# A change to a kernel

A Trainium2 kernel in Tile. Each change is traced through the code before it is run; then its result is given, and at the end why.

## The inputs

From the reference program:

~~~python
D_MODEL = 2048
BATCH = 1
SEQ = 256
DEPTH = 1
CHUNK = 64
POOL_WINDOWS = (2, 4, 8, 16)
POOL_WIDTH = D_MODEL // 2
POOL_GROUP = POOL_WIDTH // len(POOL_WINDOWS)
RET_HEADS = 8
RET_QK_DIM = 128
RET_V_DIM = 256
RET_QK_WIDTH = RET_HEADS * RET_QK_DIM
RET_V_WIDTH = RET_HEADS * RET_V_DIM
D_FF = 5632
CONV_WIDTH = 3
ROPE_BASE = 10000.0
RMS_EPS = 1e-6
GN_EPS = 1e-5
IN_SPLITS = (POOL_WIDTH, RET_QK_WIDTH, RET_QK_WIDTH, RET_V_WIDTH, RET_V_WIDTH, D_MODEL, D_MODEL)
IN_WIDTH = POOL_WIDTH + 2 * RET_QK_WIDTH + 2 * RET_V_WIDTH + 2 * D_MODEL
kernel_name = "hybrid_pool_retention_convglu_block"
_drawn_inputs = setup_inputs
def setup_inputs(seed: int = 0) -> dict:
    key = jax.random.key(seed)
    ks = jax.random.split(key, 16)
    f32 = jnp.float32
    def w(k, shape, fan_in):
        return jax.random.normal(k, shape, f32) * (fan_in ** -0.5)
    def gain(k, shape):
        return 1.0 + 0.02 * jax.random.normal(k, shape, f32)
    return {
        "x": jax.random.normal(ks[0], (BATCH, SEQ, D_MODEL), f32),
        "norm_mix": gain(ks[1], (DEPTH, D_MODEL)),
        "w_in": w(ks[2], (DEPTH, D_MODEL, IN_WIDTH), D_MODEL),
        "w_pool_group": w(ks[3], (DEPTH, len(POOL_WINDOWS), POOL_GROUP, POOL_GROUP), POOL_GROUP),
        "pool_scale": gain(ks[4], (DEPTH, POOL_WIDTH)),
        "w_pool_proj": w(ks[5], (DEPTH, POOL_WIDTH, D_MODEL), POOL_WIDTH),
        "ret_gn_gain": gain(ks[6], (DEPTH, RET_V_WIDTH)),
        "w_ret_proj": w(ks[7], (DEPTH, RET_V_WIDTH, D_MODEL), RET_V_WIDTH),
        "w_out": w(ks[8], (DEPTH, D_MODEL, D_MODEL), D_MODEL),
        "norm_ffn": gain(ks[9], (DEPTH, D_MODEL)),
        "w_up": w(ks[10], (DEPTH, D_MODEL, 2 * D_FF), D_MODEL),
        "conv_w": w(ks[11], (DEPTH, CONV_WIDTH, D_FF), CONV_WIDTH),
        "conv_b": 0.02 * jax.random.normal(ks[12], (DEPTH, D_FF), f32),
        "w_down": w(ks[13], (DEPTH, D_FF, D_MODEL), D_FF),
        "norm_final": gain(ks[14], (D_MODEL,)),
    }
def setup_inputs(seed=0):
    import zlib
    import numpy as np
    out = dict(_drawn_inputs(seed))
    spreads = {}
    factors = {'norm_mix': 3.345,
     'pool_scale': 22.078,
     'ret_gn_gain': 26.801,
     'norm_ffn': 13.707,
     'conv_b': 20.036,
     'norm_final': 7.745}
    for name, (base, spread) in spreads.items():
        noise = np.random.default_rng([zlib.crc32(name.encode()), seed]).standard_normal(out[name].shape)
        drawn = base * np.exp(spread * noise) if base else spread * noise
        out[name] = __import__('jax').numpy.asarray(drawn.astype(out[name].dtype))
    for name, factor in factors.items():
        out[name] = (out[name] * factor).astype(out[name].dtype)
    return out
~~~

## The kernel

This version passes the check below.

~~~python
from collections import deque
from contextlib import ExitStack
import concourse.bass as bass
import concourse.tile as tile
from concourse import mybir
from concourse._compat import with_exitstack
F32 = mybir.dt.float32
F32R = mybir.dt.float32r
BF16 = mybir.dt.bfloat16
I32 = mybir.dt.int32
AF = mybir.ActivationFunctionType
ALU = mybir.AluOpType
PSUM = bass.MemoryType.PSUM
P = 128
D = 2048
T = 256
TB = 2
KT = D // P
NB = 512
HEADS = 8
DV = 256
FF = 5632
NFF = FF // P
CHUNK = 64
WINDOWS = (2, 4, 8, 16)
RMS_EPS = 1e-6
GN_EPS = 1e-5
UNIT = 2048
WARM = 10
C_NFFN = 0
C_GN = 16
C_PSC = 32
C_CONVW = 40
C_CONVB = C_CONVW + 3 * NFF
C_END = C_CONVB + NFF
@with_exitstack
def tile_block(ctx: ExitStack, tc: tile.TileContext, ins, out):
    nc = tc.nc
    pe, act, dve, sp = nc.tensor, nc.scalar, nc.vector, nc.sync
    const = ctx.enter_context(tc.tile_pool(name="const", bufs=1))
    units = ctx.enter_context(tc.tile_pool(name="units", bufs=17))
    wraw = ctx.enter_context(tc.tile_pool(name="wraw", bufs=3))
    wsplit = ctx.enter_context(tc.tile_pool(name="wsplit", bufs=3))
    tmp = ctx.enter_context(tc.tile_pool(name="tmp", bufs=7))
    small = ctx.enter_context(tc.tile_pool(name="small", bufs=2))
    acc = ctx.enter_context(tc.tile_pool(name="acc", bufs=2, space=PSUM))
    aux = ctx.enter_context(tc.tile_pool(name="aux", bufs=4, space=PSUM))
    counter = [0]
    def nm(base):
        counter[0] += 1
        return f"{base}_{counter[0]}"
    def unit(dt=F32):
        return units.tile([P, UNIT], dt, tag="u", name=nm("u"))
    def t2k(n=512, dt=F32):
        return tmp.tile([P, n], dt, tag="t2k", name=nm("t"), padded_shape=[P, 512])
    def acc_pair():
        a = acc.tile([P, 2 * NB], F32, tag="acc", name=nm("acc"))
        return [a[:, i * NB : (i + 1) * NB] for i in range(2)]
    def aux_tile():
        return aux.tile([P, NB], F32, tag="aux", name=nm("aux"))
    def plain(ap):
        return ap.bitcast(F32)
    def split(hi, lo, src):
        act.activation(hi, src, AF.Copy)
        dve.tensor_tensor(lo, src, plain(hi), ALU.subtract)
    def split_scaled(hi, lo, src, scale):
        act.activation(hi, src, AF.Copy, scale=scale)
        dve.scalar_tensor_tensor(lo, src, scale, plain(hi), ALU.mult, ALU.subtract)
    def mm3(o, ah, al, bh, bl, start, stop):
        pe.matmul(o, ah, bh, start=start, stop=False)
        pe.matmul(o, ah, bl, start=False, stop=False)
        pe.matmul(o, al, bh, start=False, stop=stop)
    def load_split(src):
        raw = wraw.tile([P, 2048], F32, tag="raw", name=nm("raw"))
        sp.dma_start(raw, src)
        got = []
        for h in range(2):
            r = raw[:, h * 1024 : (h + 1) * 1024]
            hi = wsplit.tile([P, 1024], F32R, tag="hi", name=nm("hi"))
            lo = wsplit.tile([P, 1024], F32R, tag="lo", name=nm("lo"))
            split(hi, lo, r)
            got.append((hi, lo))
        return got
    def rsqrt(v, n):
        y = small.tile([P, n], F32, tag=f"rs_y{n}", name=nm("y"))
        q = small.tile([P, n], F32, tag=f"rs_q{n}", name=nm("q"))
        yi, vi = y.bitcast(I32), v.bitcast(I32)
        dve.tensor_scalar(yi, vi, 1, None, ALU.logical_shift_right)
        dve.tensor_scalar(yi, yi, -1.0, float(0x5F3759DF), ALU.mult, ALU.add)
        for _ in range(3):
            dve.tensor_tensor(q, y, y, ALU.mult)
            dve.tensor_tensor(q, q, v, ALU.mult)
            dve.tensor_scalar(q, q, -0.5, 1.5, ALU.mult, ALU.add)
            dve.tensor_tensor(y, y, q, ALU.mult)
        return y
    side = deque()
    def tick():
        if side:
            side.popleft()()
    def flush():
        while side:
            side.popleft()()
    front = const.tile([P, KT + T], F32, tag="front", name="front")
    nmix = front[:, :KT]
    xt = [unit() for _ in range(2)]
    NB_P, NB_Q, NB_K, NB_V, NB_GR, NB_SP, NB_SR = 0, 2, 4, 6, 10, 14, 18
    raws = {0: wraw.tile([P, 2048], F32, tag="raw", name=nm("raw"))}
    pieces = ((0, 1), (1, 1)) + tuple((k, 2) for k in range(2, KT, 2))
    def x_piece(k, n):
        return front[:, KT:] if k == 0 else xt[k // 8][:, (k % 8) * T : (k % 8 + n) * T]
    def w_piece(k, n):
        return raws[k // 4][:, k % 4 * NB : (k % 4 + n) * NB]
    def load_x(k, n):
        if k == 0:
            return sp.dma_start(front, ins["xt"][:, : KT + T])
        return sp.dma_start(x_piece(k, n), ins["xt"][:, KT + k * T : KT + (k + n) * T])
    def load_w(k, n, eng):
        return eng.dma_start(w_piece(k, n), ins["w_in"][NB_Q * 4 + k // 4][:, k % 4 * NB : (k % 4 + n) * NB])
    for k, n in pieces[:3]:
        tc.keep_in_program_order(load_x(k, n))
        tc.keep_in_program_order(load_w(k, n, sp if k else act))
    warm = const.tile([P, NB], BF16, tag="warm", name="warm")
    dve.memset(warm, 0.0)
    warm_a = small.tile([P, 1], F32, tag="warm_a", name="warm_a", bufs=1)
    act.activation(warm_a, warm[:, :1], AF.Copy)
    warm_ps = aux_tile()
    for _ in range(WARM):
        pe.matmul(warm_ps, warm[:, :P], warm, start=True, stop=True)
    uh = [unit(F32R) for _ in range(2)]
    ul = [unit(F32R) for _ in range(2)]
    def kview(pair, kt):
        return pair[kt // 8][:, (kt % 8) * T : (kt % 8 + 1) * T]
    first = {}
    for k0, n in pieces:
        g, at = divmod(k0, 4)
        if k0 > 2:
            if at == 0:
                raws[g] = wraw.tile([P, 2048], F32, tag="raw", name=nm("raw"))
            load_x(k0, n)
            load_w(k0, n, sp)
        x2, w2 = x_piece(k0, n), w_piece(k0, n)
        for j in range(n):
            k = k0 + j
            split_scaled(kview(uh, k), kview(ul, k), x2[:, j * T : (j + 1) * T], nmix[:, k : k + 1])
        if at % 2 == 0:
            hi = wsplit.tile([P, 1024], F32R, tag="hi", name=nm("hi"))
            lo = wsplit.tile([P, 1024], F32R, tag="lo", name=nm("lo"))
            first[g, at // 2] = (hi, lo)
        for j in range(n):
            o = slice((at + j) % 2 * NB, ((at + j) % 2 + 1) * NB)
            split(hi[:, o], lo[:, o], w2[:, j * NB : (j + 1) * NB])
    trig = const.tile([P, 2 * TB * 64], F32, tag="trig", name="trig")
    ident = const.tile([P, P], F32, tag="ident", name="ident")
    vecs = const.tile([P, C_END], F32, tag="vecs", name="vecs")
    ssq1 = small.tile([P, TB, 4], F32, tag="ssq1", name="ssq1", bufs=1)
    trig_r = const.tile([P, 2 * TB * 64], F32, tag="trig_r", name="trig_r")
    r1 = []
    def vec(c):
        return vecs[:, c : c + 1]
    ones = const.tile([P, P], F32, tag="ones", name="ones")
    dve.memset(ones, 1.0)
    def rms(ssq):
        v = small.tile([P, TB], F32, tag="rmsv", name=nm("v"))
        dve.tensor_scalar(v, ssq, 1.0 / D, RMS_EPS, ALU.mult, ALU.add)
        return rsqrt(v, TB)
    def x_squares(tb):
        xs = unit()
        sp.dma_start(xs, ins["x"][tb])
        for c in range(4):
            junk = t2k()
            act.activation(junk, xs[:, c * NB : (c + 1) * NB], AF.Square, accum_out=ssq1[:, tb, c : c + 1])
    def x_rms():
        sp.dma_start(trig, ins["trig"])
        sp.dma_start(ident, ins["ident"])
        sp.dma_start(vecs, ins["vecs"])
        ss = small.tile([P, TB], F32, tag="ss", name="ss1")
        dve.tensor_reduce(ss, ssq1, mybir.AxisListType.X, ALU.add)
        r1.append(rms(ss))
        for tb in range(TB):
            t = slice(tb * 128, (tb + 1) * 128)
            dve.tensor_scalar(trig_r[:, t], trig[:, t], r1[0][:, tb : tb + 1], None, ALU.mult)
    def product(src, start, nk, lhs_h, lhs_l, ready=None, bank=None):
        ps = [bank() for _ in range(TB)] if bank else acc_pair()
        for g in range(nk // 4):
            halves = [ready[g, 0], ready[g, 1]] if ready else load_split(src[start + g])
            for hf, (wh, wl) in enumerate(halves):
                for j in range(2):
                    kt = g * 4 + hf * 2 + j
                    s = slice(j * NB, (j + 1) * NB)
                    for tb in range(TB):
                        ah = lhs_h(kt)[:, tb * P : (tb + 1) * P]
                        al = lhs_l(kt)[:, tb * P : (tb + 1) * P]
                        mm3(ps[tb], ah, al, wh[:, s], wl[:, s], kt == 0, kt == nk - 1)
            tick()
        return ps
    def z_block(nb, ready=None, bank=None):
        return product(ins["w_in"], nb * 4, KT, lambda k: kview(uh, k), lambda k: kview(ul, k), ready, bank)
    def rotary_block(nb, qk, base, late=False, ready=None, bank=None):
        def rotate(tb, ps):
            cos = trig_r[:, tb * 128 : tb * 128 + 64].unsqueeze(1).unsqueeze(1).broadcast_to([P, 4, 2, 64])
            sin = trig_r[:, tb * 128 + 64 : tb * 128 + 128].unsqueeze(1).unsqueeze(1).broadcast_to([P, 4, 2, 64])
            v = ps.rearrange("p (h s d) -> p h s d", h=4, s=2)
            a, b, r = t2k(), t2k(), t2k()
            av, bv, rv = (x.rearrange("p (h s d) -> p h s d", h=4, s=2) for x in (a, b, r))
            dve.tensor_tensor(av, v, cos, ALU.mult)
            dve.tensor_tensor(bv, v, sin, ALU.mult)
            dve.tensor_tensor(rv[:, :, 0, :], av[:, :, 0, :], bv[:, :, 1, :], ALU.subtract)
            dve.tensor_tensor(rv[:, :, 1, :], av[:, :, 1, :], bv[:, :, 0, :], ALU.add)
            return r
        def rotate_both():
            rs = [rotate(tb, ps) for tb, ps in enumerate(pss)]
            def turn():
                pts = [aux_tile() for _ in range(TB)]
                for pt, r in zip(pts, rs):
                    for i in range(4):
                        pe.transpose(pt[:, i * P : (i + 1) * P], r[:, i * P : (i + 1) * P], ident)
                for tb, pt in enumerate(pts):
                    dst = [
                        x.rearrange("p (h t) -> p h t", t=T)[:, base : base + 4, tb * P : (tb + 1) * P] for x in qk
                    ]
                    split(dst[0], dst[1], pt.rearrange("p (h t) -> p h t", t=P))
            side.append(turn)
        pss = z_block(nb, ready, bank)
        if late:
            side.append(rotate_both)
        else:
            rotate_both()
    def scaled_split_block(nb, hi, lo, col):
        for tb, ps in enumerate(z_block(nb)):
            s = slice(tb * 1024 + col, tb * 1024 + col + NB)
            split_scaled(hi[:, s], lo[:, s], ps, r1[0][:, tb : tb + 1])
    def gate_block(nb, dst, width, col, func):
        for tb, ps in enumerate(z_block(nb)):
            s = slice(tb * width + col, tb * width + col + NB)
            act.activation(dst[:, s], ps, func, scale=r1[0][:, tb : tb + 1])
    ret_h = [unit(F32R) for _ in range(2)]
    ret_l = [unit(F32R) for _ in range(2)]
    def retention(half, qk, vh, vl):
        dec = unit()
        sp.dma_start(dec[:, : 4 * 384], ins["decay"][:, half * 4 * 384 : (half + 1) * 4 * 384])
        o_all = unit()
        mv = small.tile([P, 8, 2], F32, tag="mv", name=nm("mv"))
        scores = {}
        def score(hd):
            q3 = [x[:, hd * T : (hd + 1) * T] for x in qk]
            k3 = [x[:, (4 + hd) * T : (5 + hd) * T] for x in qk]
            ps = aux_tile()
            mm3(ps[:, :T], k3[0][:, :P], k3[1][:, :P], q3[0], q3[1], True, True)
            mm3(ps[:, T : T + P], k3[0][:, P:], k3[1][:, P:], q3[0][:, P:], q3[1][:, P:], True, True)
            s = t2k(384, F32)
            sh = t2k(384, F32R)
            sl = t2k(384, F32R)
            dve.tensor_tensor(s, ps[:, :384], dec[:, hd * 384 : (hd + 1) * 384], ALU.mult)
            split(sh, sl, s)
            scores[hd] = (sh, sl)
        def output(hd):
            sh, sl = scores.pop(hd)
            po = aux_tile()
            v0 = slice(hd * DV, (hd + 1) * DV)
            v1 = slice(1024 + hd * DV, 1024 + (hd + 1) * DV)
            mm3(po[:, :DV], sh[:, :P], sl[:, :P], vh[:, v0], vl[:, v0], True, True)
            mm3(po[:, DV:], sh[:, P : 2 * P], sl[:, P : 2 * P], vh[:, v0], vl[:, v0], True, False)
            mm3(po[:, DV:], sh[:, 2 * P :], sl[:, 2 * P :], vh[:, v1], vl[:, v1], False, True)
            for tb in range(TB):
                st = small.tile([P, 6], F32, tag="st", name=nm("st"))
                dve.bn_stats(st, po[:, tb * DV : (tb + 1) * DV])
                dve.bn_aggr(mv[:, hd * 2 + tb, :], st)
            ov = o_all.rearrange("p (b h e) -> p b h e", b=TB, h=4)
            act.activation(ov[:, :, hd, :], po.rearrange("p (b e) -> p b e", b=TB), AF.Copy)
        side.append(lambda: score(0))
        for hd in range(1, 4):
            side.append(lambda hd=hd: (score(hd), output(hd - 1)))
        side.append(lambda: output(3))
        return o_all, mv
    def group_norm(half, o_all, mv, sg):
        got = []
        def scale():
            var = small.tile([P, 8], F32, tag="var", name=nm("var"))
            dve.tensor_scalar(var, mv[:, :, 1], GN_EPS, None, ALU.add)
            got.append(rsqrt(var, 8))
        def apply(hd):
            rg = got[0]
            for tb in range(TB):
                i = hd * 2 + tb
                s = slice(tb * 1024 + hd * DV, tb * 1024 + (hd + 1) * DV)
                dve.tensor_scalar(o_all[:, s], o_all[:, s], mv[:, i, 0:1], rg[:, i : i + 1], ALU.subtract, ALU.mult)
                dve.tensor_tensor(o_all[:, s], o_all[:, s], sg[:, s], ALU.mult)
        def turn(heads):
            pts = [aux_tile() for _ in heads]
            for pt, hd in zip(pts, heads):
                for c in range(2):
                    for tb in range(TB):
                        ct = hd * 2 + c
                        pe.transpose(
                            pt[:, c * T + tb * P : c * T + (tb + 1) * P],
                            o_all[:, tb * 1024 + ct * P : tb * 1024 + (ct + 1) * P],
                            ident,
                        )
            for pt, hd in zip(pts, heads):
                for c in range(2):
                    ct = half * 8 + hd * 2 + c
                    split_scaled(kview(ret_h, ct), kview(ret_l, ct), pt[:, c * T : (c + 1) * T], vec(C_GN + ct))
        side.append(lambda: (scale(), apply(0)))
        side.append(lambda: apply(1))
        side.append(lambda: apply(2))
        side.append(lambda: (turn((0, 1)), apply(3)))
        side.append(lambda: None)
        side.append(lambda: turn((2, 3)))
    for _ in range(KT // 4 + 2):
        side.append(lambda: None)
    side.append(lambda: x_squares(0))
    side.append(lambda: x_squares(1))
    side.append(x_rms)
    for half in range(2):
        qk = [unit(F32R), unit(F32R)]
        if half == 0:
            rotary_block(NB_Q, qk, 0, late=True, ready=first, bank=aux_tile)
            rotary_block(NB_K, qk, 4, late=True)
        else:
            rotary_block(NB_Q + half, qk, 0)
            rotary_block(NB_K + half, qk, 4)
        vh, vl = unit(F32R), unit(F32R)
        for c in range(2):
            scaled_split_block(NB_V + 2 * half + c, vh, vl, c * NB)
        flush()
        o_all, mv = retention(half, qk, vh, vl)
        sg = unit()
        for c in range(2):
            gate_block(NB_GR + 2 * half + c, sg, 1024, c * NB, AF.Silu)
        flush()
        group_norm(half, o_all, mv, sg)
    ph, pl = unit(F32R), unit(F32R)
    for c in range(2):
        scaled_split_block(NB_P + c, ph, pl, c * NB)
    flush()
    cnt = const.tile([P, 4, 16], F32, tag="cnt", name="cnt")
    sp.dma_start(cnt, ins["invcnt"])
    pm_raw = wraw.tile([P, 2048], F32, tag="raw", name="pm_raw")
    sp.dma_start(pm_raw[:, : 4 * 384], ins["poolmat"])
    pm = unit(F32R)
    act.activation(pm[:, : 4 * 384], pm_raw[:, : 4 * 384], AF.Copy)
    wg_raw = wraw.tile([P, 2048], F32, tag="raw", name="wg_raw")
    sp.dma_start(wg_raw, ins["w_pool_group"])
    wg_h, wg_l = unit(F32R), unit(F32R)
    split(wg_h, wg_l, wg_raw)
    mix_h, mix_l = unit(F32R), unit(F32R)
    pooled = {}
    def pool(g):
        m0 = pm[:, g * 384 : g * 384 + T]
        m1 = pm[:, g * 384 + T : (g + 1) * 384]
        ps = aux_tile()
        for c in range(2):
            ct = g * 2 + c
            for x in (ph, pl):
                pe.matmul(
                    ps[:, c * T : (c + 1) * T], x[:, ct * P : (ct + 1) * P], m0, start=x is ph, stop=False
                )
            for x in (ph, pl):
                pe.matmul(
                    ps[:, c * T + P : (c + 1) * T],
                    x[:, 1024 + ct * P : 1024 + (ct + 1) * P],
                    m1,
                    start=False,
                    stop=x is pl,
                )
        s = t2k()
        sv, pv = (x.rearrange("p (c t) -> p c t", c=2) for x in (s, ps))
        dve.tensor_scalar(s, ps, 1.0 / WINDOWS[g], None, ALU.mult)
        dve.tensor_tensor(sv[:, :, :16], pv[:, :, :16], cnt[:, g : g + 1, :].broadcast_to([P, 2, 16]), ALU.mult)
        pooled[g] = (t2k(512, F32R), t2k(512, F32R))
        split(pooled[g][0], pooled[g][1], s)
    def mix(g):
        xh, xl = pooled.pop(g)
        ps = aux_tile()
        for m in range(2):
            for k in range(2):
                w = slice((g * 2 + k) * T + m * P, (g * 2 + k) * T + (m + 1) * P)
                x = slice(k * T, (k + 1) * T)
                mm3(ps[:, m * T : (m + 1) * T], wg_h[:, w], wg_l[:, w], xh[:, x], xl[:, x], k == 0, k == 1)
        for m in range(2):
            dt = g * 2 + m
            split_scaled(
                mix_h[:, dt * T : (dt + 1) * T],
                mix_l[:, dt * T : (dt + 1) * T],
                ps[:, m * T : (m + 1) * T],
                vec(C_PSC + dt),
            )
    side.append(lambda: pool(0))
    for g in range(1, 4):
        side.append(lambda g=g: (pool(g), mix(g - 1)))
    side.append(lambda: mix(3))
    sgp = [unit(), unit()]
    sgr = [unit(), unit()]
    for base, dst in ((NB_SP, sgp), (NB_SR, sgr)):
        for nb in range(4):
            gate_block(base + nb, dst[nb // 2], 1024, (nb % 2) * NB, AF.Sigmoid)
    flush()
    mg_h = [unit(F32R) for _ in range(2)]
    mg_l = [unit(F32R) for _ in range(2)]
    for nb in range(4):
        psp = product(
            ins["w_pool_proj"],
            nb * 2,
            8,
            lambda k: mix_h[:, k * T : (k + 1) * T],
            lambda k: mix_l[:, k * T : (k + 1) * T],
        )
        cols = [slice(tb * 1024 + (nb % 2) * NB, tb * 1024 + (nb % 2 + 1) * NB) for tb in range(TB)]
        gated = [t2k() for _ in range(TB)]
        for tb in range(TB):
            dve.tensor_tensor(gated[tb], psp[tb], sgp[nb // 2][:, cols[tb]], ALU.mult)
        psr = product(ins["w_ret_proj"], nb * 4, KT, lambda k: kview(ret_h, k), lambda k: kview(ret_l, k))
        for tb in range(TB):
            a, b = gated[tb], t2k()
            dve.tensor_tensor(b, psr[tb], sgr[nb // 2][:, cols[tb]], ALU.mult)
            dve.tensor_tensor(a, a, b, ALU.add)
        def turn(merged=gated, nb=nb):
            pts = [aux_tile() for _ in range(TB)]
            for pt, a in zip(pts, merged):
                for c in range(4):
                    pe.transpose(pt[:, c * P : (c + 1) * P], a[:, c * P : (c + 1) * P], ident)
            n0 = (nb % 2) * 4
            for tb, pt in enumerate(pts):
                dst = [
                    x[nb // 2].rearrange("p (k t) -> p k t", t=T)[:, n0 : n0 + 4, tb * P : (tb + 1) * P]
                    for x in (mg_h, mg_l)
                ]
                split(dst[0], dst[1], pt.rearrange("p (c t) -> p c t", t=P))
        side.append(turn)
    ht = [unit(F32R) for _ in range(4)]
    def hview(kt):
        return ht[kt // 4][:, (kt % 4) * 2 * T : (kt % 4 + 1) * 2 * T]
    ssq2 = small.tile([P, TB, 4], F32, tag="ssq2", name="ssq2", bufs=1)
    h = [unit() for _ in range(TB)]
    for tb in range(TB):
        sp.dma_start(h[tb], ins["x"][tb])
    def h_squares(nb):
        for tb in range(TB):
            junk = t2k()
            s = slice(nb * NB, (nb + 1) * NB)
            act.activation(junk, h[tb][:, s], AF.Square, accum_out=ssq2[:, tb, nb : nb + 1])
    def turn_h(nb):
        pts = [aux_tile() for _ in range(2)]
        for c in range(4):
            ct = nb * 4 + c
            for tb in range(TB):
                o = c % 2 * T + tb * P
                pe.transpose(pts[c // 2][:, o : o + P], h[tb][:, ct * P : (ct + 1) * P], ident)
        for c in range(4):
            ct = nb * 4 + c
            o = slice(c % 2 * T, (c % 2 + 1) * T)
            split_scaled(hview(ct)[:, :T], hview(ct)[:, T:], pts[c // 2][:, o], vec(C_NFFN + ct))
    for nb in range(4):
        ps = product(ins["w_out"], nb * 4, KT, lambda k: kview(mg_h, k), lambda k: kview(mg_l, k))
        s = slice(nb * NB, (nb + 1) * NB)
        for tb in range(TB):
            dve.tensor_tensor(h[tb][:, s], ps[tb], h[tb][:, s], ALU.add)
        side.append(lambda nb=nb: turn_h(nb))
        side.append(lambda nb=nb: h_squares(nb))
    rb = const.tile([P, T], F32, tag="rb", name="rb")
    def norm2():
        ss = small.tile([P, TB], F32, tag="ss", name="ss")
        dve.tensor_reduce(ss, ssq2, mybir.AxisListType.X, ALU.add)
        r2 = rms(ss)
        pb = aux_tile()
        for tb in range(TB):
            dg = tmp.tile([P, P], F32, tag="dg", name=nm("dg"), bufs=1)
            dve.tensor_scalar(dg, ident, r2[:, tb : tb + 1], None, ALU.mult)
            pe.matmul(pb[:, tb * P : (tb + 1) * P], ones, dg, start=True, stop=True)
        dve.tensor_copy(rb, pb[:, :T])
    side.append(norm2)
    ah = [unit(F32R) for _ in range((NFF + 7) // 8)]
    al = [unit(F32R) for _ in range((NFF + 7) // 8)]
    for j in range(NFF):
        o = acc_pair()
        w2 = [load_split(ins["w_up"][2 * j + half]) for half in range(2)]
        def wide(half, hf):
            for i in range(8):
                kt = hf * 8 + i
                pe.matmul(o[half], w2[half][hf][0][:, i * P : (i + 1) * P], hview(kt), start=kt == 0, stop=False)
                if i % 4 == 3:
                    tick()
        def narrow(half, hf):
            for i in range(8):
                kt = hf * 8 + i
                wl = w2[half][hf][1][:, i * P : (i + 1) * P]
                pe.matmul(o[half][:, :T], wl, hview(kt)[:, :T], start=False, stop=kt == KT - 1)
        if j == 0:
            for hf in range(2):
                for part in (wide, narrow):
                    for half in range(2):
                        part(half, hf)
        else:
            for half in range(2):
                for part in (wide, narrow):
                    for hf in range(2):
                        part(half, hf)
        small_part, gu = t2k(), t2k()
        for half in range(2):
            act.activation(small_part[:, half * T : (half + 1) * T], o[half][:, T:], AF.Copy)
        for half in range(2):
            h2 = slice(half * T, (half + 1) * T)
            dve.tensor_tensor(gu[:, h2], o[half][:, :T], small_part[:, h2], ALU.add)
        gv = gu.rearrange("p (s t) -> p s t", s=2)
        dve.tensor_tensor(gv, gv, rb.unsqueeze(1).broadcast_to([P, 2, T]), ALU.mult)
        g, u = gu[:, :T], gu[:, T:]
        c = t2k(T)
        w = [vec(C_CONVW + i * NFF + j) for i in range(3)]
        dve.tensor_scalar(c, g, w[2], None, ALU.mult)
        dve.scalar_tensor_tensor(c[:, 1:], g[:, : T - 1], w[1], c[:, 1:], ALU.mult, ALU.add)
        dve.scalar_tensor_tensor(c[:, 2:], g[:, : T - 2], w[0], c[:, 2:], ALU.mult, ALU.add)
        act.activation(c, c, AF.Silu, bias=vec(C_CONVB + j))
        dve.tensor_tensor(c, c, u, ALU.mult)
        s = slice((j % 8) * T, (j % 8 + 1) * T)
        split(ah[j // 8][:, s], al[j // 8][:, s], c)
    gf = unit()
    sp.dma_start(gf, ins["norm_final"].broadcast_to([P, D]))
    ssq3 = small.tile([P, TB, 5], F32, tag="ssq3", name="ssq3", bufs=1)
    part = small.tile([P, TB], F32, tag="part", name="part", bufs=1)
    def residual(tb, nb, ps):
        n = NB // 2 if nb == 3 else NB
        g = t2k() if nb == 3 else h[tb][:, nb * NB : (nb + 1) * NB]
        a = None
        for c in range(0, NB, n):
            s = slice(nb * NB + c, nb * NB + c + n)
            dve.tensor_tensor(h[tb][:, s], ps[:, c : c + n], h[tb][:, s], ALU.add)
            junk = t2k()
            i = nb + c // n
            act.activation(junk[:, :n], h[tb][:, s], AF.Square, accum_out=ssq3[:, tb, i : i + 1])
        for c in range(0, NB, n):
            s = slice(nb * NB + c, nb * NB + c + n)
            if c:
                a = small.tile([P, 1], F32, tag="fin0", name=nm("fin"))
                dve.tensor_scalar(a, ssq3[:, tb, 3:4], 1.0 / D, part[:, tb : tb + 1], ALU.mult, ALU.add)
            dve.tensor_tensor(g[:, c : c + n], h[tb][:, s], gf[:, s], ALU.mult)
        return g, a
    def finish(tb, last, a):
        v, y, q = (small.tile([P, 1], F32, tag=f"fin{i}", name=nm("fin")) for i in range(1, 4))
        act.activation(y, ssq3[:, tb, 4:5], AF.Sqrt, scale=1.0 / D, bias=a)
        dve.tensor_scalar(v, ssq3[:, tb, 4:5], 1.0 / D, a, ALU.mult, ALU.add)
        r = small.tile([P, 1], F32, tag="fin_r", name=nm("r"))
        dve.reciprocal(y, y)
        dve.tensor_scalar(q, y, y, v, ALU.mult, ALU.mult)
        dve.tensor_scalar(q, q, -0.5, 1.5, ALU.mult, ALU.add)
        dve.tensor_tensor(r, y, q, ALU.mult)
        for nb in range(4):
            s = slice(nb * NB, (nb + 1) * NB)
            g = last if nb == 3 else h[tb][:, s]
            o = t2k()
            if nb:
                dve.tensor_scalar(o, g, r, None, ALU.mult)
            else:
                act.activation(o, g, AF.Copy, scale=r)
            (sp if nb else act).dma_start(out[tb * P : (tb + 1) * P, s], o)
    for nb in range(3):
        ps = product(ins["w_down"], nb * 11, NFF, lambda k: kview(ah, k), lambda k: kview(al, k))
        for tb in range(TB):
            residual(tb, nb, ps[tb])
    for tb in range(TB):
        dve.tensor_reduce(part[:, tb : tb + 1], ssq3[:, tb, :3], mybir.AxisListType.X, ALU.add)
    dve.tensor_scalar(part, part, 1.0 / D, RMS_EPS, ALU.mult, ALU.add)
    act.activation(warm_a, part[:, :1], AF.Sqrt)
    LAST = 8
    ps = [acc_pair()[0] for _ in range(TB)]
    held = []
    for g in range(NFF // 4):
        if g * 4 >= NFF - LAST and g == NFF // 4 - 1:
            raw = wraw.tile([P, 2048], F32, tag="raw", name=nm("raw"))
            sp.dma_start(raw, ins["w_down"][33 + g])
            hi, lo = unit(F32R), unit(F32R)
            halves = []
            for h2 in range(2):
                s = slice(h2 * 1024, (h2 + 1) * 1024)
                split(hi[:, s], lo[:, s], raw[:, s])
                halves.append((hi[:, s], lo[:, s]))
        else:
            halves = load_split(ins["w_down"][33 + g])
        for hf, (wh, wl) in enumerate(halves):
            for j in range(2):
                kt = g * 4 + hf * 2 + j
                s = slice(j * NB, (j + 1) * NB)
                def mm(tb, kt=kt, wh=wh[:, s], wl=wl[:, s]):
                    t = slice(tb * P, (tb + 1) * P)
                    mm3(ps[tb], kview(ah, kt)[:, t], kview(al, kt)[:, t], wh, wl, kt == 0, kt == NFF - 1)
                mm(0)
                if kt < NFF - LAST:
                    mm(1)
                else:
                    held.append(mm)
    finish(0, *residual(0, 3, ps[0]))
    for mm in held:
        mm(1)
    finish(1, *residual(1, 3, ps[1]))
def _blocks(w, np):
    k, n = w.shape
    a = w.reshape(k // 512, 4, P, n // NB, NB).transpose(3, 0, 2, 1, 4)
    return np.ascontiguousarray(a).reshape(-1, P, 4 * NB)
def _columns(v):
    return v.reshape(-1, P).T
def _arrays(np, x, norm_mix, w_in, w_pool_group, pool_scale, w_pool_proj, ret_gn_gain,
            w_ret_proj, w_out, norm_ffn, w_up, conv_w, conv_b, w_down, norm_final):
    f = np.float32
    a = {}
    x = np.asarray(x)[0]
    xt = np.ascontiguousarray(x.T.reshape(KT, P, T).transpose(1, 0, 2)).reshape(P, KT * T)
    a["xt"] = np.concatenate([_columns(np.asarray(norm_mix)[0]), xt], axis=1)
    a["x"] = x.reshape(TB, P, D)
    a["w_in"] = _blocks(np.asarray(w_in)[0], np)
    a["w_pool_proj"] = _blocks(np.asarray(w_pool_proj)[0], np)
    a["w_ret_proj"] = _blocks(np.asarray(w_ret_proj)[0], np)
    a["w_out"] = _blocks(np.asarray(w_out)[0], np)
    a["w_down"] = _blocks(np.asarray(w_down)[0], np)
    up = np.asarray(w_up)[0].reshape(KT, P, 2, NFF, P).transpose(3, 2, 1, 0, 4)
    a["w_up"] = np.ascontiguousarray(up).reshape(2 * NFF, P, KT * P)
    g = np.asarray(w_pool_group)[0].reshape(4, 2, P, 256).transpose(2, 0, 1, 3)
    a["w_pool_group"] = np.ascontiguousarray(g).reshape(P, 2048)
    cw = np.asarray(conv_w)[0].reshape(3, NFF, P).transpose(2, 0, 1).reshape(P, 3 * NFF)
    a["vecs"] = np.concatenate(
        [
            _columns(np.asarray(norm_ffn)[0]),
            _columns(np.asarray(ret_gn_gain)[0]),
            _columns(np.asarray(pool_scale)[0]),
            cw,
            _columns(np.asarray(conv_b)[0]),
        ],
        axis=1,
    )
    a["norm_final"] = np.asarray(norm_final).reshape(1, D)
    t = np.arange(T)
    inv = 10000.0 ** (-np.arange(64) / 64.0)
    ang = t[:, None].astype(f) * inv.astype(f)[None, :]
    ang = ang.astype(np.float64)
    trig = np.stack([np.cos(ang), np.sin(ang)], axis=1).astype(f)
    a["trig"] = np.ascontiguousarray(trig.reshape(TB, P, 128).transpose(1, 0, 2)).reshape(P, 2 * TB * 64)
    log_g = np.log(1.0 - 2.0 ** (-5.0 - np.arange(HEADS)))
    j, i = t[:, None], t[None, :]
    gap = np.where(j // CHUNK <= i // CHUNK, np.abs(i - j), np.inf)
    dec = np.exp(gap[None] * log_g[:, None, None]) * 128.0**-0.5
    dec = np.concatenate([dec[:, :P, :], dec[:, P:, P:]], axis=2).astype(f)
    a["decay"] = np.ascontiguousarray(dec.transpose(1, 0, 2)).reshape(P, HEADS * 384)
    cnt = np.stack([np.minimum(t + 1, w) for w in WINDOWS])
    cnt = (1.0 / cnt[:, :16]).astype(f).reshape(1, 4, 16)
    a["invcnt"] = np.ascontiguousarray(np.broadcast_to(cnt, (P, 4, 16)))
    win = np.stack([((j <= i) & (j > i - w)).astype(f) - np.minimum(i + 1, w) * (i == j) for w in WINDOWS])
    win = np.concatenate([win[:, :P, :], win[:, P:, P:]], axis=2).astype(f)
    a["poolmat"] = np.ascontiguousarray(win.transpose(1, 0, 2)).reshape(P, 4 * 384)
    a["ident"] = np.eye(P, dtype=f)
    return a
def kernel(**inputs):
    import numpy as np
    import concourse.bacc as bacc
    from concourse.bass_utils import run_bass_kernel_spmd
    arrays = _arrays(np, **inputs)
    nc = bacc.Bacc("TRN2", target_bir_lowering=False, num_devices=1)
    feed, ins = {}, {}
    for name, a in arrays.items():
        a = np.ascontiguousarray(a)
        feed[f"in_{name}"] = a
        ins[name] = nc.dram_tensor(f"in_{name}", a.shape, mybir.dt.from_np(a.dtype), kind="ExternalInput").ap()
    out = nc.dram_tensor("out_0", (T, D), F32, kind="ExternalOutput").ap()
    with tile.TileContext(nc) as tc:
        tile_block(tc, ins, out)
    r = run_bass_kernel_spmd(nc, [feed], core_ids=[0])
    return r.results[0]["out_0"].reshape(1, T, D)
~~~

## The check

Each version is built for the chip and then run in the instruction-level simulator with its race detector on. The run must end, and the outputs must be finite and agree with the reference within bounds. A version can fail by a data race, a semaphore race, a deadlock, NaN or inf, wrong values, a read of memory that it has not written, or a refusal by the build. The simulator fills memory that was never written with NaN and refuses most reads of bytes that still belong to an earlier tile. Tile gives a tile its slot at its first write; tiles of one tag take their slots in the order in which the code first writes them, while other ready work may be reordered; a deadlock over slots is found when the kernel is built.

## Change 1, to the kernel above

~~~diff
--- before.py
+++ after.py
@@ -27,6 +27,7 @@
 GN_EPS = 1e-5
 UNIT = 2048
 WARM = 10
+STRASSEN = (1, 4, 7, 10, 13, 16)
 C_NFFN = 0
 C_GN = 16
 C_PSC = 32
@@ -40,10 +41,10 @@
     const = ctx.enter_context(tc.tile_pool(name="const", bufs=1))
     units = ctx.enter_context(tc.tile_pool(name="units", bufs=17))
     wraw = ctx.enter_context(tc.tile_pool(name="wraw", bufs=3))
-    wsplit = ctx.enter_context(tc.tile_pool(name="wsplit", bufs=3))
+    wsplit = ctx.enter_context(tc.tile_pool(name="wsplit", bufs=4))
     tmp = ctx.enter_context(tc.tile_pool(name="tmp", bufs=7))
     small = ctx.enter_context(tc.tile_pool(name="small", bufs=2))
-    acc = ctx.enter_context(tc.tile_pool(name="acc", bufs=2, space=PSUM))
+    acc = ctx.enter_context(tc.tile_pool(name="acc", bufs=4, space=PSUM))
     aux = ctx.enter_context(tc.tile_pool(name="aux", bufs=4, space=PSUM))
     counter = [0]
     def nm(base):
@@ -53,9 +54,8 @@
         return units.tile([P, UNIT], dt, tag="u", name=nm("u"))
     def t2k(n=512, dt=F32):
         return tmp.tile([P, n], dt, tag="t2k", name=nm("t"), padded_shape=[P, 512])
-    def acc_pair():
-        a = acc.tile([P, 2 * NB], F32, tag="acc", name=nm("acc"))
-        return [a[:, i * NB : (i + 1) * NB] for i in range(2)]
+    def acc_tile():
+        return acc.tile([P, NB], F32, tag="acc", name=nm("acc"))
     def aux_tile():
         return aux.tile([P, NB], F32, tag="aux", name=nm("aux"))
     def plain(ap):
@@ -180,7 +180,7 @@
             t = slice(tb * 128, (tb + 1) * 128)
             dve.tensor_scalar(trig_r[:, t], trig[:, t], r1[0][:, tb : tb + 1], None, ALU.mult)
     def product(src, start, nk, lhs_h, lhs_l, ready=None, bank=None):
-        ps = [bank() for _ in range(TB)] if bank else acc_pair()
+        ps = [(bank or acc_tile)() for _ in range(TB)]
         for g in range(nk // 4):
             halves = [ready[g, 0], ready[g, 1]] if ready else load_split(src[start + g])
             for hf, (wh, wl) in enumerate(halves):
@@ -468,11 +468,28 @@
             dve.tensor_scalar(dg, ident, r2[:, tb : tb + 1], None, ALU.mult)
             pe.matmul(pb[:, tb * P : (tb + 1) * P], ones, dg, start=True, stop=True)
         dve.tensor_copy(rb, pb[:, :T])
+    h_out = [tc.dram_tile([P, D], F32, name=f"h_out{tb}") for tb in range(TB)]
+    def put_away():
+        for tb in range(TB):
+            sp.dma_start(h_out[tb], h[tb])
     side.append(norm2)
-    ah = [unit(F32R) for _ in range((NFF + 7) // 8)]
-    al = [unit(F32R) for _ in range((NFF + 7) // 8)]
+    side.append(put_away)
+    plain_h = [unit(F32R) for _ in range(4)]
+    plain_l = [unit(F32R) for _ in range(4)]
+    sums_h = [unit(F32R) for _ in range(3)]
+    sums_l = [unit(F32R) for _ in range(3)]
+    plain_groups = [g for g in range(NFF // 2) if g not in STRASSEN]
+    def plain_a(g, k, t):
+        n = plain_groups.index(g) * 2 + k
+        o = n % 8 * T
+        return [x[n // 8][:, o + t.start : o + t.stop] for x in (plain_h, plain_l)]
+    def sums_a(g, c):
+        n = STRASSEN.index(g)
+        o = n % 2 * 7 * P
+        return [x[n // 2][:, o + c.start : o + c.stop] for x in (sums_h, sums_l)]
+    cs = None
     for j in range(NFF):
-        o = acc_pair()
+        o = [acc_tile() for _ in range(2)]
         w2 = [load_split(ins["w_up"][2 * j + half]) for half in range(2)]
         def wide(half, hf):
             for i in range(8):
@@ -510,16 +527,35 @@
         dve.scalar_tensor_tensor(c[:, 1:], g[:, : T - 1], w[1], c[:, 1:], ALU.mult, ALU.add)
         dve.scalar_tensor_tensor(c[:, 2:], g[:, : T - 2], w[0], c[:, 2:], ALU.mult, ALU.add)
         act.activation(c, c, AF.Silu, bias=vec(C_CONVB + j))
-        dve.tensor_tensor(c, c, u, ALU.mult)
-        s = slice((j % 8) * T, (j % 8 + 1) * T)
-        split(ah[j // 8][:, s], al[j // 8][:, s], c)
-    gf = unit()
-    sp.dma_start(gf, ins["norm_final"].broadcast_to([P, D]))
+        grp, odd = divmod(j, 2)
+        if grp not in STRASSEN:
+            dve.tensor_tensor(c, c, u, ALU.mult)
+            split(*plain_a(grp, odd, slice(0, T)), c)
+        elif not odd:
+            cs = t2k()
+            dve.tensor_tensor(cs[:, P : 2 * P], c[:, :P], u[:, :P], ALU.mult)
+            dve.tensor_tensor(cs[:, :P], c[:, P:], u[:, P:], ALU.mult)
+        else:
+            dve.tensor_tensor(cs[:, 2 * P :], c, u, ALU.mult)
+            a21, a11, a12, a22 = (cs[:, i * P : (i + 1) * P] for i in range(4))
+            st = t2k()
+            s1, s2, s3, s4 = (st[:, i * P : (i + 1) * P] for i in range(4))
+            split(*sums_a(grp, slice(0, 3 * P)), cs[:, P:])
+            dve.tensor_tensor(s1, a21, a22, ALU.add)
+            dve.tensor_tensor(s2, s1, a11, ALU.subtract)
+            dve.tensor_tensor(s3, a11, a21, ALU.subtract)
+            dve.tensor_tensor(s4, a12, s2, ALU.subtract)
+            split(*sums_a(grp, slice(3 * P, 7 * P)), st)
+    h = [unit() for _ in range(TB)]
+    for tb in range(TB):
+        sp.dma_start(h[tb], h_out[tb])
     ssq3 = small.tile([P, TB, 5], F32, tag="ssq3", name="ssq3", bufs=1)
     part = small.tile([P, TB], F32, tag="part", name="part", bufs=1)
     def residual(tb, nb, ps):
         n = NB // 2 if nb == 3 else NB
         g = t2k() if nb == 3 else h[tb][:, nb * NB : (nb + 1) * NB]
+        gf = t2k()
+        sp.dma_start(gf, ins["norm_final"][:, nb * NB : (nb + 1) * NB].broadcast_to([P, NB]))
         a = None
         for c in range(0, NB, n):
             s = slice(nb * NB + c, nb * NB + c + n)
@@ -532,7 +568,11 @@
             if c:
                 a = small.tile([P, 1], F32, tag="fin0", name=nm("fin"))
                 dve.tensor_scalar(a, ssq3[:, tb, 3:4], 1.0 / D, part[:, tb : tb + 1], ALU.mult, ALU.add)
-            dve.tensor_tensor(g[:, c : c + n], h[tb][:, s], gf[:, s], ALU.mult)
+            dve.tensor_tensor(g[:, c : c + n], h[tb][:, s], gf[:, c : c + n], ALU.mult)
+        if nb == 2:
+            pt = part[:, tb : tb + 1]
+            dve.tensor_reduce(pt, ssq3[:, tb, :3], mybir.AxisListType.X, ALU.add)
+            dve.tensor_scalar(pt, pt, 1.0 / D, RMS_EPS, ALU.mult, ALU.add)
         return g, a
     def finish(tb, last, a):
         v, y, q = (small.tile([P, 1], F32, tag=f"fin{i}", name=nm("fin")) for i in range(1, 4))
@@ -552,45 +592,104 @@
             else:
                 act.activation(o, g, AF.Copy, scale=r)
             (sp if nb else act).dma_start(out[tb * P : (tb + 1) * P, s], o)
-    for nb in range(3):
-        ps = product(ins["w_down"], nb * 11, NFF, lambda k: kview(ah, k), lambda k: kview(al, k))
-        for tb in range(TB):
-            residual(tb, nb, ps[tb])
+    NG = NFF // 2
+    TAIL = 2
+    def pair(p, final_banks, sum_banks):
+        p2, p3, p4, c22 = final_banks
+        p1, p5, p6, p7 = sum_banks
+        first_of = {id(x): None for x in (*final_banks, *sum_banks)}
+        def mm(o, a, b, last=False):
+            start = first_of.pop(id(o), 0) is None
+            mm3(o, *a, *b, start, last)
+        def load(g):
+            raw = wraw.tile([P, 2048], F32, tag="raw", name=nm("raw"))
+            sp.dma_start(raw, ins["w_down"][p * NG + g])
+            return raw
+        def pieces(src):
+            hi = wsplit.tile([P, 1024], F32R, tag="hi", name=nm("hi"))
+            lo = wsplit.tile([P, 1024], F32R, tag="lo", name=nm("lo"))
+            split(hi, lo, src)
+            return [(hi[:, i * NB : (i + 1) * NB], lo[:, i * NB : (i + 1) * NB]) for i in range(2)]
+        def strassen(g, last):
+            raw = load(g)
+            b21, b11, b12, b22 = (raw[:, i * NB : (i + 1) * NB] for i in range(4))
+            t13 = unit()[:, : 2 * NB]
+            dve.tensor_tensor(t13, raw[:, 2 * NB :], raw[:, NB : 3 * NB], ALU.subtract)
+            q21, q11 = pieces(raw[:, : 2 * NB])
+            dve.tensor_tensor(b12, b22, t13[:, :NB], ALU.subtract)
+            q2, q22 = pieces(raw[:, 2 * NB :])
+            both = unit(F32R)
+            split(both[:, : 2 * NB], both[:, 2 * NB :], t13)
+            q1, q3 = ((both[:, i * NB : (i + 1) * NB], both[:, (2 + i) * NB : (3 + i) * NB]) for i in range(2))
+            dve.tensor_tensor(b21, b21, b12, ALU.subtract)
+            four = wsplit.tile([P, 1024], F32R, tag="hi", name=nm("four"))
+            q4 = (four[:, :NB], four[:, NB:])
+            split(*q4, b21)
+            a = [sums_a(g, slice(i * P, (i + 1) * P)) for i in range(7)]
+            a11, a12, a22, s1, s2, s3, s4 = a
+            mm(p1, a11, q11, last)
+            mm(p2, a12, q21)
+            mm(p6, s2, q2, last)
+            mm(p3, s4, q22)
+            mm(p7, s3, q3, last)
+            mm(p5, s1, q1, last)
+            mm(p4, a22, q4)
+        def plain(g, halves, tb, half, last):
+            o = ((p2, p3), (p4, c22))[tb][half]
+            t = slice(tb * P, (tb + 1) * P)
+            for i, k in enumerate((1, 0) if half == 0 else (0, 1)):
+                mm(o, plain_a(g, k, t), halves[half][i], last and i == 1)
+        held = []
+        for g in range(NG):
+            if g in STRASSEN:
+                strassen(g, g == STRASSEN[-1])
+                if g == STRASSEN[-1]:
+                    left, right = (slice((2 * p + i) * NB, (2 * p + i + 1) * NB) for i in range(2))
+                    u1, u2, u3 = t2k(), t2k(), t2k()
+                    act.activation(u1, p1, AF.Copy)
+                    dve.tensor_tensor(u2, p6, u1, ALU.add)
+                    dve.tensor_tensor(u3, p7, u2, ALU.add)
+                    dve.tensor_tensor(h[0][:, right], p5, h[0][:, right], ALU.add)
+                    dve.tensor_tensor(h[1][:, right], p5, h[1][:, right], ALU.add)
+                    dve.tensor_tensor(h[0][:, left], u1, h[0][:, left], ALU.add)
+                    dve.tensor_tensor(h[0][:, right], u2, h[0][:, right], ALU.add)
+                    dve.tensor_tensor(h[1][:, left], u3, h[1][:, left], ALU.add)
+                    dve.tensor_tensor(h[1][:, right], u3, h[1][:, right], ALU.add)
+                continue
+            if p == 1 and g == NG - 1:
+                raw = load(g)
+                hi, lo = unit(F32R), unit(F32R)
+                for i in range(2):
+                    s = slice(i * 1024, (i + 1) * 1024)
+                    split(hi[:, s], lo[:, s], raw[:, s])
+                q = [(hi[:, i * NB : (i + 1) * NB], lo[:, i * NB : (i + 1) * NB]) for i in range(4)]
+                halves = [q[:2], q[2:]]
+            else:
+                raw = load(g)
+                halves = [pieces(raw[:, i * 1024 : (i + 1) * 1024]) for i in range(2)]
+            wait = p == 1 and g >= NG - TAIL
+            for half in range(2):
+                for tb in range(TB):
+                    run = lambda g=g, halves=halves, tb=tb, half=half: plain(g, halves, tb, half, g == NG - 1)
+                    if wait and tb:
+                        held.append((half, run))
+                    else:
+                        run()
+        return sorted(held, key=lambda x: x[0])
+    final = [acc_tile() for _ in range(4)]
+    pair(0, final, [aux_tile() for _ in range(4)])
     for tb in range(TB):
-        dve.tensor_reduce(part[:, tb : tb + 1], ssq3[:, tb, :3], mybir.AxisListType.X, ALU.add)
-    dve.tensor_scalar(part, part, 1.0 / D, RMS_EPS, ALU.mult, ALU.add)
-    act.activation(warm_a, part[:, :1], AF.Sqrt)
-    LAST = 8
-    ps = [acc_pair()[0] for _ in range(TB)]
-    held = []
-    for g in range(NFF // 4):
-        if g * 4 >= NFF - LAST and g == NFF // 4 - 1:
-            raw = wraw.tile([P, 2048], F32, tag="raw", name=nm("raw"))
-            sp.dma_start(raw, ins["w_down"][33 + g])
-            hi, lo = unit(F32R), unit(F32R)
-            halves = []
-            for h2 in range(2):
-                s = slice(h2 * 1024, (h2 + 1) * 1024)
-                split(hi[:, s], lo[:, s], raw[:, s])
-                halves.append((hi[:, s], lo[:, s]))
-        else:
-            halves = load_split(ins["w_down"][33 + g])
-        for hf, (wh, wl) in enumerate(halves):
-            for j in range(2):
-                kt = g * 4 + hf * 2 + j
-                s = slice(j * NB, (j + 1) * NB)
-                def mm(tb, kt=kt, wh=wh[:, s], wl=wl[:, s]):
-                    t = slice(tb * P, (tb + 1) * P)
-                    mm3(ps[tb], kview(ah, kt)[:, t], kview(al, kt)[:, t], wh, wl, kt == 0, kt == NFF - 1)
-                mm(0)
-                if kt < NFF - LAST:
-                    mm(1)
-                else:
-                    held.append(mm)
-    finish(0, *residual(0, 3, ps[0]))
-    for mm in held:
-        mm(1)
-    finish(1, *residual(1, 3, ps[1]))
+        for i in range(2):
+            residual(tb, i, final[tb * 2 + i])
+    act.activation(warm_a, ssq3[:, 1, 1:2], AF.Sqrt)
+    final = [aux_tile() for _ in range(4)]
+    held = pair(1, final, [acc_tile() for _ in range(4)])
+    residual(0, 2, final[0])
+    finish(0, *residual(0, 3, final[1]))
+    for half, run in held:
+        run()
+    residual(1, 2, final[2])
+    finish(1, *residual(1, 3, final[3]))
 def _blocks(w, np):
     k, n = w.shape
     a = w.reshape(k // 512, 4, P, n // NB, NB).transpose(3, 0, 2, 1, 4)
@@ -609,7 +708,9 @@
     a["w_pool_proj"] = _blocks(np.asarray(w_pool_proj)[0], np)
     a["w_ret_proj"] = _blocks(np.asarray(w_ret_proj)[0], np)
     a["w_out"] = _blocks(np.asarray(w_out)[0], np)
-    a["w_down"] = _blocks(np.asarray(w_down)[0], np)
+    dn = np.asarray(w_down)[0].reshape(NFF // 2, 2, P, 2, 2, NB)
+    dn = np.stack([dn[:, 1, :, :, 0], dn[:, 0, :, :, 0], dn[:, 0, :, :, 1], dn[:, 1, :, :, 1]], axis=3)
+    a["w_down"] = np.ascontiguousarray(dn.transpose(2, 0, 1, 3, 4)).reshape(NFF, P, 4 * NB)
     up = np.asarray(w_up)[0].reshape(KT, P, 2, NFF, P).transpose(3, 2, 1, 0, 4)
     a["w_up"] = np.ascontiguousarray(up).reshape(2 * NFF, P, KT * P)
     g = np.asarray(w_pool_group)[0].reshape(4, 2, P, 256).transpose(2, 0, 1, 3)
@@ -651,7 +752,7 @@
     import concourse.bacc as bacc
     from concourse.bass_utils import run_bass_kernel_spmd
     arrays = _arrays(np, **inputs)
-    nc = bacc.Bacc("TRN2", target_bir_lowering=False, num_devices=1)
+    nc = bacc.Bacc("TRN2", target_bir_lowering=False, num_devices=1, dynamic_dma_scratch_size=2048)
     feed, ins = {}, {}
     for name, a in arrays.items():
         a = np.ascontiguousarray(a)
~~~

### Trace

1. Hunks in order.
 - `STRASSEN = (1, 4, 7, 10, 13, 16)` names six of 22 groups of `w_down` rows.
 - `wsplit` goes from 3 to 4 bufs (tags `hi`, `lo`, 4 KiB each). `acc` becomes four one-bank tiles. `units` stays at `bufs=17`.
 - `acc_tile` replaces `acc_pair`; `product` takes two single banks.
 - `h_out` DRAM tiles and `put_away` are added. `ah`/`al` (12 units) become `plain_h`, `plain_l` (4 each) and `sums_h`, `sums_l` (3 each).
 - The FFN loop writes either plain splits or seven Strassen operands. `h` is reloaded from `h_out`; the `gf` unit becomes a `t2k` per `residual`.
 - The last product becomes `pair(0)` and `pair(1)` with all eight PSUM banks and new `unit()` temporaries `t13` and `both`.
 - `_arrays` reorders `w_down`; the DMA scratch becomes 2048.

2. SBUF space per partition. Units 17 × 8 = 136 KiB, wraw 24, wsplit 4 × 8 = 32, tmp 14 plus 0.5 for `dg`: 206.5 KiB. The const tiles are 1088 + 1024 + 1024 + 512 + 864 + 1024 + 512 + 256 + 1024 = 7328 bytes, so about 213.7 KiB, and the small pool adds one or two. The Trainium skill gives 224 KiB active less a 16 KiB descriptor scratch. With the printed scratch of 2048 bytes, about 222 KiB remain if that argument sizes the carveout, which its name indicates. The sum fits.

3. PSUM. `acc` is 4 × 2 KiB and `aux` is 4 × 2 KiB: eight banks, the whole of a partition by the Trainium skill's PSUM page. `pair(0)` takes four `acc` as final and four `aux` as sums; `pair(1)` the reverse. `pair(1)`'s new `aux` tiles wait on `pair(0)`'s sums, read by `u1`, `u2`, `u3` and the `p5` adds at group 16; its `acc` tiles wait on the `residual` calls before it. No bank wait is circular.

4. Accumulation flags. `first_of.pop(id(o), 0) is None` is true for the first product in a bank and false afterwards, since the key is gone. For `p2` the first is `plain(0, ..., tb=0, half=0)`; for `p1` it is group 1. Each bank holds one group over all its columns, so the clear of a whole bank harms no neighbour. `last` falls on group 16 for sums and on group 21, i == 1, for finals. This closes.

5. Index capacity. There are 16 plain groups, so `n` runs 0 to 31 and `n // 8` 0 to 3: four units. Strassen groups are n = 0 to 5, two per unit, with offset 0 or 896 and end 1792 of 2048: three units. First writes: plain unit 0 at j=0, sums 0 at j=3, plain 1 at j=12 (group 6), sums 1 at j=15, plain 2 at j=24 (group 12), sums 2 at j=27, plain 3 at j=36 (group 18). All 14 are written.

6. Does the name `h` or `plain` mislead an older closure? `turn_h`, `h_squares` and `put_away` close over `h`, which is rebound later. They run through `tick()`: at j=0 four `wide` calls give eight ticks, and only `turn_h(3)`, `h_squares(3)`, `norm2`, `put_away` are queued. All run before the rebind. Inside `pair`, `plain` and `pieces` are locals; `split` uses the outer `plain`. Closed.

7. Unit slots during the FFN. The old `h` dies after `put_away`'s DMAs. At j=36: `ht` 4, three plain pairs 6, three sums pairs 6: 16. `plain_h[3]` takes slot 17, and `plain_l[3]` must wait for an `ht` tile, last read by matmuls at j=43. Does that deadlock on `t2k`, with `c` held from j=36 on? After j=41 six `c` tiles (36 to 41) are held; `small_part` of j=42 takes the seventh, and `gu` waits. But four `acc` banks hold `o` for both j=42 and j=43, so their matmuls need no evacuation of j=42. Weight raw and split tiles are of other tags and flow on. The matmuls end, `ht` frees, `plain_l[3]` is written and the `c` tiles go. This can proceed, provided ready work is reordered past the blocked evacuation.

8. Unit slots at the reload. `h = [unit() for _ in range(TB)]` is written by `sp.dma_start(h[tb], h_out[tb])` after `ht` is dead. Live: 8 plain + 6 sums + 2 `h` = 16. These last long: `pair(1)` reads every `plain_a` and `sums_a` again, and `h` is read until `finish`. So during all of `pair(0)` exactly 17 − 16 = 1 unit slot is free.

9. Can one Strassen group run in one free unit slot? In `strassen(1, False)` of `pair(0)`:
 `t13 = unit()[:, : 2 * NB]` and `dve.tensor_tensor(t13, raw[:, 2 * NB :], raw[:, NB : 3 * NB], ALU.subtract)` write the first temporary, slot 17.
 `both = unit(F32R)` and `split(both[:, : 2 * NB], both[:, 2 * NB :], t13)` follow. The first instruction of that split is an activation from `t13` into `both`; it is the first write of `both`, so it needs a slot while reading `t13`. The second, the subtract, reads `t13` too.
 Thus `t13` cannot be released until `both` has a slot: two at once are needed, 16 + 2 = 18 against 17.

10. Could something else give up a slot? `ht`, the old `h`, `mg_h`, `mg_l`, the gates and the attention units are already dead and are not in the 16. `plain_*` units 0 to 3 hold groups up to 21, `sums_*` groups up to 16, and their last readers are in `pair(1)`, whose own `both` tiles come after this one. The `h` tiles wait to be added to after group 16 and in `residual`. Every release lies behind an instruction that depends on group 1's `q1`, `q3` accumulation or on tiles of tag `u` written later.

11. Could reordering place `both` before `h`? Tiles of one tag are first written in code order, and the `h` DMAs come before `pair(0)`, so `h[0]`, `h[1]` take slots before `t13` and `both`. Dtype does not help either: `F32` and `F32R` units share the tag `u`. The `gf` removal frees a unit, but it is already left out of the 16.

12. Remaining places. In `strassen`, tags `hi`: `q21/q11`, `q2/q22` and `four` are three of 4 slots; `lo` two. `raw` is updated in place in tracked order: `b12` only after `t13` read those columns, and `b21` only after `pieces(raw[:, : 2 * NB])` read `b21` and `b11`. The last load's `hi, lo = unit(F32R), unit(F32R)` in `pair(1)` also wants two slots with `h` and late operands live. `tc.dram_tile` has no printed definition, so nothing is claimed on it.

13. Weighing. The squeeze at j=36 is survivable. The shortage at group 1 of `pair(0)` holds on every schedule: 14 operand units, 2 `h` and `t13` fill 17 slots, and the instruction that would free `t13` needs the eighteenth. No earlier fault in values or legality was found, and a slot cycle is met when the kernel is built. The forecast is a deadlock over the `u` slots.

Verdict before the run: it deadlocks (chance of passing: 6 in 100).

### Result

The version deadlocked.

~~~text
DeadlockException: Deadlock detected!
Tile u_1645_10150 (needed by I-10151, InstActivation from kernel.py::64) is waiting for a slot of tag 'u' of pool 'units' (bufs=17); all of that tag's slots are held by u_1624_10089, u_1625_10090, u_1640_10139, u_928_5537, u_929_5538, u_930_5539, u_931_5540, u_932_5541, u_933_5542, u_934_5543, u_935_5544, u_936_5545, u_937_5546, u_938_5547, u_939_5548, u_940_5549, u_941_5550.
Tile raw_1675_10355 (needed by I-10356, InstDMACopy from kernel.py::606) is waiting for a slot of tag 'raw' of pool 'wraw' (bufs=3); all of that tag's slots are held by raw_1657_10246, raw_1665_10287, raw_1670_10321.
If the tiles on a line above must be live at the same time, raise bufs= for their tag or give some of them another tag.
  line 762, in kernel: with tile.TileContext(nc) as tc:
~~~

## Trying a fix

Step 9 found this fault: `u_1645` is `both` of group 1, `u_1640` is its `t13`, `u_1624` and `u_1625` are the reloaded `h`, and 928 to 941 are the 14 operand units. The raw line only follows. `t13` fills 4 KiB, so a `wsplit` slot holds it.

~~~diff
--- before.py
+++ after.py
@@ -614,5 +614,5 @@
             raw = load(g)
             b21, b11, b12, b22 = (raw[:, i * NB : (i + 1) * NB] for i in range(4))
-            t13 = unit()[:, : 2 * NB]
+            t13 = wsplit.tile([P, 2 * NB], F32, tag="lo", name=nm("t13"))
             dve.tensor_tensor(t13, raw[:, 2 * NB :], raw[:, NB : 3 * NB], ALU.subtract)
             q21, q11 = pieces(raw[:, : 2 * NB])
~~~

Units then peak at 14 + 2 + `both` = 17. Tag `lo` holds `t13` and two pieces, three of 4; `hi` stays at three. No space is added. The last load of `pair(1)` finds two units, since the sums die by group 16. Each `both` waits only for earlier matmuls. What remains is a fault in values or in the DRAM reload that the deadlock hid; the recounted operand order and signs agree, so passing is likely. Chance of passing: 88 in 100.

The patched version passed the check.

The run confirms that moving `t13` closes the deadlock, and no second fault appeared; the patched version was not run on a chip. The patch cures the fault for the check and keeps the whole change. It gives up some room for overlap: with `t13`, a Strassen group takes three of four `lo` slots instead of two, leaving one for the next group's first piece. The code shows no other place that needs mending.

## Why change 1 failed

The rule that decides the case comes from the check's text: a tile takes its slot at its first write, and here the instruction that makes that write also reads another tile of the same tag. Before the change, 12 units of `ah` and `al`, two `h` and `gf` made 15 lasting tiles, and in the `w_down` products only the last load's `hi` and `lo` came on top, so `bufs=17` was enough there.

On a chip. The build stops while the instructions are being ordered, so no program exists and nothing reaches a chip.

The trace in hindsight. The forecast was right. Step 9 decided it, with steps 8, 10 and 11 fixing the 16 lasting tiles. Step 7's squeeze at j=36 rested on ready work being reordered past blocked work; the message settles it, since both later `h` tiles and `t13` already held slots. Step 2 rested on a reading of `dynamic_dma_scratch_size`, and step 12 left `tc.dram_tile` open; the patched version keeps both and passes. Step 12's remark on the last `hi, lo = unit(F32R), unit(F32R)` names no second fault: the patched version keeps that line with 17 slots.

To carry over. When a change adds temporaries to a shared slot tag, count the tiles that stay live across the whole loop, then add the most temporaries that must hold slots at once, among them all those that one instruction reads and first writes, and compare the sum with `bufs`.
